# A change to a kernel

A Trainium2 kernel in Tile for eight cores. Each change is traced through the code before it is run; then its result is given, and at the end why.

## The inputs

From the reference program:

~~~python
D_MODEL = 2048
BATCH = 1
SEQ = 512
DEPTH = 1
N_META = 16
GRID_W = 64
Q_BLOCK = 128
HEAD_DIM = 128
MIX_WIDTH = D_MODEL
A_WIDTH = MIX_WIDTH // 2
A_HEADS = A_WIDTH // HEAD_DIM
A_KV_HEADS = 2
A_GROUP = A_HEADS // A_KV_HEADS
B_WIDTH = MIX_WIDTH - A_WIDTH
B_V_DIM = HEAD_DIM
B_QK_DIM = HEAD_DIM // 2
B_HEADS = B_WIDTH // B_V_DIM
ROPE_THETA = 10000.0
NORM_EPS = 1e-6
A_Q_COLS = A_HEADS * HEAD_DIM
A_KV_COLS = A_KV_HEADS * HEAD_DIM
A_GATE_COLS = A_WIDTH
B_QK_COLS = B_HEADS * 2 * B_QK_DIM
B_V_COLS = B_HEADS * B_V_DIM
B_GATE_COLS = B_WIDTH
IN_PROJ_SIZES = (A_Q_COLS, A_KV_COLS, A_KV_COLS, A_GATE_COLS,
                 B_QK_COLS, B_QK_COLS, B_V_COLS, B_GATE_COLS)
IN_PROJ_WIDTH = sum(IN_PROJ_SIZES)
SPLIT_POINTS = tuple(int(c) for c in np.cumsum(IN_PROJ_SIZES)[:-1])
kernel_name = "hybrid_gqa_axial_diffattn_alibi_sandwich"
_drawn_inputs = setup_float32
def setup_float32(seed: int = 0) -> dict:
    key = jax.random.key(0)
    ks = jax.random.split(key, 13)
    f32 = jnp.float32
    return {
        "x": jax.random.normal(ks[0], (BATCH, SEQ, D_MODEL), f32),
        "meta_tokens": jax.random.normal(ks[1], (N_META, D_MODEL), f32),
        "pre_norm_g": 1.0 + 0.02 * jax.random.normal(ks[2], (DEPTH, D_MODEL), f32),
        "w_in": jax.random.normal(ks[3], (DEPTH, D_MODEL, IN_PROJ_WIDTH), f32) * D_MODEL ** -0.5,
        "q_norm_g": 1.0 + 0.02 * jax.random.normal(ks[4], (DEPTH, HEAD_DIM), f32),
        "k_norm_g": 1.0 + 0.02 * jax.random.normal(ks[5], (DEPTH, HEAD_DIM), f32),
        "lambda_q1": 0.1 * jax.random.normal(ks[6], (DEPTH, B_QK_DIM), f32),
        "lambda_k1": 0.1 * jax.random.normal(ks[7], (DEPTH, B_QK_DIM), f32),
        "lambda_q2": 0.1 * jax.random.normal(ks[8], (DEPTH, B_QK_DIM), f32),
        "lambda_k2": 0.1 * jax.random.normal(ks[9], (DEPTH, B_QK_DIM), f32),
        "subln_g": 1.0 + 0.02 * jax.random.normal(ks[10], (DEPTH, B_V_DIM), f32),
        "w_out": jax.random.normal(ks[11], (DEPTH, MIX_WIDTH, D_MODEL), f32) * MIX_WIDTH ** -0.5,
        "post_norm_g": 1.0 + 0.02 * jax.random.normal(ks[12], (DEPTH, D_MODEL), f32),
    }
def setup_float32(seed=0):
    import zlib
    import numpy as np
    out = dict(_drawn_inputs(seed))
    spreads = {}
    factors = {'q_norm_g': 25.986,
     'k_norm_g': 21.807,
     'lambda_q1': 3.014,
     'lambda_k2': 8.0,
     'subln_g': 9.347,
     'post_norm_g': 35.769}
    for name, (base, spread) in spreads.items():
        noise = np.random.default_rng([zlib.crc32(name.encode()), seed]).standard_normal(out[name].shape)
        drawn = base * np.exp(spread * noise) if base else spread * noise
        out[name] = __import__('jax').numpy.asarray(drawn.astype(out[name].dtype))
    for name, factor in factors.items():
        out[name] = (out[name] * factor).astype(out[name].dtype)
    return out
def setup_inputs():
    return {k: jnp.asarray(v).astype(jnp.bfloat16) for k, v in setup_float32(0).items()}
~~~

## The kernel

This version passes the check below.

~~~python
import math
import numpy as np
import concourse.bass as bass
import concourse.tile as tile
from concourse import mybir
from concourse.libnrt import PhysicalAddress, get_dma_mask_from_physical, logical_to_physical_core_id
from concourse.masks import make_identity
BF = mybir.dt.bfloat16
F32 = mybir.dt.float32
ACT = mybir.ActivationFunctionType
ALU = mybir.AluOpType
AX = mybir.AxisListType
G = [list(range(8))]
EPS = 1e-6
D = 2048
KT = 16
NB = 4
TO_ROOT = (3,)
QA, KA, VA, GA, QB, KB, VB, GB = 0, 1024, 1280, 1536, 2560, 3584, 4608, 5632
ORDER = """
kb0:m2 kb1 bias lam1 subs kbm:m1 lamE kTe:A lam2 qb0:m0 kTm vA:A kN qb1 kn qa0:m2 qz:A kR:G S0:s gb0:m0 t00
t10 qa1 e00 e10 S1:s gb1 qs0 t01 qs1 qr0 t11 gb2 e01 rr0 qn0:D e11 rp0:G KX:t1 S2:s qR0:G KXe:A rr1 gb3 t02
t12 qa2:m2 e02 a0 gbE rp1:G qa3 e12 gbM:D a1 gbL QX0:t1 T0:t0 rr2 S3:s gbX Te0:D rp2:G ga0:m1 QXe0:A t03 qs3
qs2 a2 T1:t1 e03 ga1 gbG Te1:A t13 P0:m0 qr1 T2:t1 o20 SA0:s qn1:D or0:A e13 Te2:D N0:m0 qR1:G P1:m2 m0 ga2
nl0 o21 rr3 ea0 rp3:D N1:m0 ga3 a3 nl1 og0 ne1 m1 ne0 T3:t1 ob0 gaE or1:D P2:m0 Te3:D og1 QX1:t0 ea1 gaM:D ob1
P3:m2 rl0 o22 ra0:D sB0 gaL rl1 ra1:D TA0:t1 o23 QXe1:D gaX or3:D SA1:s TAe0:D or2:A og3 gaG N3:m2 og2 PA0:m0
nl3 TA1:t1 ne3 pg0 ob_0:m1 m2 TAe1:A sA0 ob3 m3 ea2 PA1:m0 ob_1:m2 pg1 ea3 rl2 ra2:G N2:m0 oa_0 rl3 nl2 sA1
ra3:D ne2 ob2 TA2:t1 ysq0 TA3:t0 sB1 TAe2:A oa_1 ss0 yp0 TAe3:A PA2:m1 ysq1 PA3:m0 pg2 ss1 ys0 pg3 sA2 ob_2:m1
yp1 yl0 sA3 ys1 yl1 fi0 ob_3:m2 fr0 fi1 fr1 oa_2 oa_3 ysq2 ss2 yp2 ysq3 ss3 yp3 ys2 yl2 fi2 ys3 fr2 yl3 fi3
fr3
"""
def input_shard_spec():
    eight = ("core_a", "core_b", "hbm")
    return {"w_out": (None, None, eight), "post_norm_g": (None, eight), "meta_tokens": (eight, None)}
def rope_tables():
    inv = 10000.0 ** (-np.arange(0, 64, 2, dtype=np.float32) / 64.0)
    t = np.arange(512)
    row = (t // 64).astype(np.float32)[:, None] * inv[None]
    col = (t % 64).astype(np.float32)[:, None] * inv[None]
    ang = np.concatenate([row, col], 1)
    both = np.stack([np.cos(ang), np.sin(ang)], 0).astype(np.float32)
    return both.reshape(2, 4, 128, 64).transpose(2, 0, 1, 3).copy()
def kernel(tc, ins, outs):
    nc = tc.nc
    E = mybir.EngineType
    SYNC = mybir.DependencyInfo(mybir.DependencyClass.Sync, mybir.DependencyReason.DATA)
    def after(a, b):
        tc.add_manual_dep(a.ins, b.ins.name, SYNC, reason="order")
    x = ins["x"][0]
    w = ins["w_in"][0].rearrange("(t p) c -> p t c", p=128)
    w_out = ins["w_out"][0].rearrange("(t p) c -> p t c", p=128)
    out = outs[0][0]
    rope_d = nc.inline_tensor(rope_tables(), name="rope_tab")
    slope_d = nc.inline_tensor(
        (-(2.0 ** -(np.arange(8, dtype=np.float32) + 1.0))).reshape(8, 1).astype(np.float32), name="slope_tab"
    )
    with (
        tc.sbuf_pool(name="c", bufs=1) as cp,
        tc.sbuf_pool(name="wk", bufs=2) as wp,
        tc.sbuf_pool(name="w3", bufs=3) as w3,
        tc.tile_pool(name="tp", bufs=1, space=bass.MemoryType.PSUM) as tpp,
        tc.tile_pool(name="mm", bufs=1, space=bass.MemoryType.PSUM) as mmp,
        tc.tile_pool(name="sp", bufs=1, space=bass.MemoryType.PSUM) as spp,
    ):
        hs = [cp.tile([128, 4, 64], BF, name=f"hs{c}") for c in range(4)]
        hms = cp.tile([128, KT, 2], BF, name="hms")
        hmr = cp.tile([128, 8, KT, 2], BF, name="hmr")
        hc = [cp.tile([128, 4, 512], BF, name=f"hc{c}") for c in range(4)]
        kvm = cp.tile([128, 5, 64], BF, name="kvm")
        kvall = cp.tile([128, 8, 5, 64], BF, name="kvall")
        obs = [cp.tile([128, 2, 128], BF, name=f"obs{b}") for b in range(2)]
        obr = [cp.tile([128, 8, 2, 128], BF, name=f"obr{b}") for b in range(2)]
        oas = [cp.tile([128, 128], BF, name=f"oas{b}") for b in range(NB)]
        oar = [cp.tile([128, 8, 128], BF, name=f"oar{b}") for b in range(NB)]
        sss = [cp.tile([128, 1], F32, name=f"sss{b}") for b in range(NB)]
        ssr = [cp.tile([128, 8, 1], F32, name=f"ssr{b}") for b in range(NB)]
        fs = [cp.tile([128, 256], BF, name=f"fs{b}") for b in range(NB)]
        fr = [cp.tile([128, 8, 256], BF, name=f"fr{b}") for b in range(NB)]
        for b in TO_ROOT:
            nc.vector.memset(fr[b][:], 0.0)
        shared = hc + [hmr, kvall] + obr + oar + ssr + fr
        with (
            tc.manual_schedule(),
            tc.collective(replica_groups=G, shared_outs=[t[:] for t in shared], sems=len(shared) + 1) as cc,
        ):
            kernel_body(nc, tc, cc, ins, after, x, w, w_out, out, rope_d, slope_d, cp, wp, w3, tpp, mmp, spp,
                        hs, hms, hc, hmr, kvm, kvall, obs, obr, oas, oar, sss, ssr, fs, fr)
def kernel_body(nc, tc, cc, ins, after, x, w, w_out, out, rope_d, slope_d, cp, wp, w3, tpp, mmp, spp,
                hs, hms, hc, hmr, kvm, kvall, obs, obr, oas, oar, sss, ssr, fs, fr):
    sem_i = [0]
    local = cc.sems[-1]
    ninc = nc.gpsimd.remote_dma_broadcast_local_sem_inc
    def to_root(dst, src):
        sem = cc.sems[sem_i[0]]
        sem_i[0] += 1
        for arm in tc.SwitchCoreId([mybir.EngineType.Pool], n=128):
            rank = arm.logical % 8
            first = arm.logical - rank
            phys = [logical_to_physical_core_id(first + r, arm.node_id_4) for r in range(8)]
            masks = [get_dma_mask_from_physical(p, phys[0]) for p in phys]
            root = PhysicalAddress.from_phys(phys[0], node_id=arm.node_id_4)
            cc.remote_dma(dst[:, rank], src, remote_sem=sem, pid=root.pnc, routing_id=arm.pa.rid, dma_engine_mask=masks[rank])
            if rank == 0:
                cc.wait_inc(sem, sum(m.bit_count() for m in masks), acquire=[dst])
    def bcast(dst, src, pat):
        sem = cc.sems[sem_i[0]]
        sem_i[0] += 1
        inc = cc.remote_dma_broadcast_einops(dst, src, remote_sem=sem, repeat=pat)
        cc.wait_inc(sem, inc, acquire=[dst])
    nc.scalar.preload_act_table_set("natural_log_exp_and_others")
    wz = cp.tile([128, 512], BF, name="wz")
    nc.vector.memset(wz[:], 0.0)
    def warm(n, cols=512):
        pw = spp.tile([128, 512], F32, name="s")
        for _ in range(n):
            nc.tensor.matmul(pw[:, 0:cols], lhsT=wz[:, 0:128], rhs=wz[:, 0:cols], start=True, stop=True)
    warm(5)
    xs = cp.tile([66, D], BF, name="xs")
    pid = nc.sync.partition_id()
    nc.sync.dma_start(out=xs[0:64, :], in_=x[bass.ds(pid * 64, 64), :])
    nc.scalar.dma_start(out=xs[64:66, :], in_=ins["meta_tokens"][:, :])
    g16 = cp.tile([128, 128], BF, name="g16")
    nc.vector.memset(g16[:], 0.0)
    nc.scalar.dma_start(out=g16[0:16, :], in_=ins["pre_norm_g"][0].rearrange("(t p) -> t p", p=128))
    dpid = nc.vector.partition_id()
    apid = nc.scalar.partition_id()
    wkv = cp.tile([128, KT, 192], BF, name="wkv")
    wq = {n: cp.tile([128, KT, 128], BF, name=f"w{n}") for n in ("kb", "qb", "qa", "gb", "ga")}
    wo = cp.tile([128, KT, 256], BF, name="wo")
    xcol = cp.tile([128, 4, 256], BF, name="xcol")
    kvoff = KA + (pid // 4) * 128 + ((pid // 2) % 2) * 256 + (pid % 2) * 64
    for h in range(2):
        k = slice(8 * h, 8 * h + 8)
        nc.sync.dma_start(out=wkv[:, k, 64:192], in_=w[:, k, bass.ds(VB + pid * 128, 128)])
        nc.sync.dma_start(out=wkv[:, k, 0:64], in_=w[:, k, bass.ds(kvoff, 64)])
    ident = cp.tile([128, 128], BF, name="ident")
    ones = cp.tile([128, 128], BF, name="ones")
    make_identity(nc, ident[:])
    gain = cp.tile([128, 2, 128], BF, name="gain")
    rope = cp.tile([128, 2, 4, 64], F32, name="rope")
    lamv = cp.tile([128, 4, 64], BF, name="lamv")
    subc = cp.tile([128, 1], BF, name="subc")
    slope = cp.tile([128, 1], F32, name="slope")
    pg = cp.tile([128, 256], BF, name="pg")
    mT = cp.tile([128, KT, 128], BF, name="mT")
    nc.gpsimd.memset(mT[:], 0.0)
    nc.gpsimd.memset(ones[:], 1.0)
    epsc = cp.tile([128, 1], F32, name="epsc")
    nc.vector.memset(epsc[:], EPS)
    def rsqrt(dst, src, n):
        t = wp.tile([src.shape[0], src.shape[1]], F32, name="rs_t")
        nc.scalar.activation(t[:], src, ACT.Ln, bias=epsc[0 : src.shape[0], 0:1], scale=1.0 / n)
        nc.scalar.activation(dst, t[:], ACT.Exp, scale=-0.5)
    gT = cp.tile([128, KT], BF, name="gT")
    pt = tpp.tile([128, 128], BF, name="t0")
    nc.tensor.transpose(pt[:], g16[:], ident[:])
    nc.vector.tensor_copy(gT[:], pt[:, 0:KT])
    warm(7)
    ssx = cp.tile([66, 2], F32, name="ssx")
    rx = cp.tile([66, 2], F32, name="rx")
    xq = cp.tile([66, 2, 1024], BF, name="xq")
    nc.scalar.activation(xq[:, 0, :], xs[:, 0:1024], ACT.Square, accum_out=ssx[:, 0:1])
    nc.vector.tensor_tensor_reduce(out=xq[:, 1, :], in0=xs[:, 1024:2048], in1=xs[:, 1024:2048], scale=1.0 / D, scalar=EPS, op0=ALU.mult, op1=ALU.add, accum_out=ssx[:, 1:2])
    nc.scalar.activation(rx[:, 0:1], ssx[:, 0:1], ACT.Ln, bias=ssx[:, 1:2], scale=1.0 / D)
    nc.scalar.activation(rx[:, 1:2], rx[:, 0:1], ACT.Exp, scale=-0.5)
    dh = cp.tile([66, 66], BF, name="dh")
    dl = cp.tile([66, 66], BF, name="dl")
    nc.vector.tensor_scalar(out=dh[:], in0=ident[0:66, 0:66], scalar1=rx[:, 1:2], scalar2=None, op0=ALU.mult)
    nc.vector.scalar_tensor_tensor(out=dl[:], in0=ident[0:66, 0:66], scalar=rx[:, 1:2], in1=dh[:], op0=ALU.mult, op1=ALU.subtract)
    ev = None
    for c in range(4):
        pt = tpp.tile([128, 4, 66], F32, name=f"t{1 - c}") if c < 2 else mmp.tile([128, 4, 66], F32, name=f"m{c - 2}")
        for i in range(4):
            kt = 4 * c + i
            nc.tensor.matmul(pt[:, i, :], lhsT=xs[:, 128 * kt : 128 * kt + 128], rhs=dh[:], start=True, stop=False)
            nc.tensor.matmul(pt[:, i, :], lhsT=xs[:, 128 * kt : 128 * kt + 128], rhs=dl[:], start=False, stop=True)
        ev = nc.vector.tensor_tensor(out=hs[c][:], in0=pt[:, :, 0:64], in1=gT[:, 4 * c : 4 * c + 4].unsqueeze(2).broadcast_to([128, 4, 64]), op=ALU.mult)
        nc.vector.tensor_tensor(out=hms[:, 4 * c : 4 * c + 4, :], in0=pt[:, :, 64:66], in1=gT[:, 4 * c : 4 * c + 4].unsqueeze(2).broadcast_to([128, 4, 2]), op=ALU.mult)
        sem = cc.sems[sem_i[0]]
        sem_i[0] += 1
        inc = 0
        for i in range(4):
            inc += cc.remote_dma_broadcast_einops(hc[c][:, i, :].rearrange("p (r f) -> p r f", r=8), hs[c][:, i, :], remote_sem=sem, repeat="R p f -> S p R f", local_sem=local)
        cc.wait_inc(sem, inc, acquire=[hc[c][:]])
    bcast(hmr[:], hms[:], "R p k f -> S p R k f")
    ld = []
    def load(o, i):
        d = nc.sync.dma_start(out=o, in_=i)
        if len(ld) < 3:
            after(d, ev)
        else:
            after(d, ld[-3])
        ld.append(d)
    load(slope[:], slope_d[bass.ds(pid, 1), 0].partition_broadcast(128))
    load(rope[:], rope_d[:, :, :, :])
    nc.sync.dma_start(out=subc[:], in_=ins["subln_g"][0].rearrange("(p f) -> p f", f=1))
    nc.sync.dma_start(out=pg[:], in_=ins["post_norm_g"][0].partition_broadcast(128))
    for n, o in (("kb", KB), ("qb", QB), ("qa", QA), ("gb", GB), ("ga", GA)):
        for h in range(2):
            k = slice(8 * h, 8 * h + 8)
            load(wq[n][:, k, :], w[:, k, bass.ds(o + pid * 128, 128)])
    for h in range(2):
        load(wo[:, 8 * h : 8 * h + 8, :], w_out[:, 8 * h : 8 * h + 8, :])
    load(xcol[:], x[:, bass.ds(pid * 256, 256)].rearrange("(j p) c -> p j c", p=128))
    nc.gpsimd.dma_start(out=gain[:, 0, :], in_=ins["q_norm_g"][0].partition_broadcast(128))
    nc.gpsimd.dma_start(out=gain[:, 1, :], in_=ins["k_norm_g"][0].partition_broadcast(128))
    for i, n in enumerate(("lambda_q1", "lambda_k1", "lambda_q2", "lambda_k2")):
        nc.gpsimd.dma_start(out=lamv[:, i, :], in_=ins[n][0].partition_broadcast(128))
    dist = cp.tile([128, 912], F32, name="dist")
    biasT = cp.tile([128, 912], F32, name="biasT")
    nc.gpsimd.iota(dist[:], pattern=[[-1, 912]], base=400, channel_multiplier=1, allow_small_or_imprecise_dtypes=True)
    nc.gpsimd.tensor_scalar(out=dist[:], in0=dist[:], scalar1=slope[:, 0:1], scalar2=0.0, op0=ALU.mult, op1=ALU.add)
    cg = cp.tile([128, 2, 4, 128], F32, name="cg")
    sg = cp.tile([128, 2, 4, 128], F32, name="sg")
    gq = cp.tile([128, 2, 128], F32, name="gq")
    gn = cp.tile([128, 2, 128], F32, name="gn")
    sc = (1.0 / math.sqrt(128.0), 1.0)
    for i in range(2):
        nc.gpsimd.tensor_scalar(out=gq[:, i, :], in0=gain[:, i, :], scalar1=sc[i], scalar2=0.0, op0=ALU.mult, op1=ALU.add)
        nc.gpsimd.tensor_scalar(out=gn[:, i, :], in0=gain[:, i, :], scalar1=-sc[i], scalar2=0.0, op0=ALU.mult, op1=ALU.add)
    vB = cp.tile([128, 5, 128], BF, name="vB")
    warm(4, 256)
    kv = spp.tile([128, 3, 512], F32, name="s")
    kvo = [kv[:, j // 2, 192 * (j % 2) : 192 * (j % 2) + 192] for j in range(5)]
    for c in range(4):
        for j in range(4):
            for i in range(4):
                kt = 4 * c + i
                nc.tensor.matmul(kvo[j], lhsT=hc[c][:, i, 128 * j : 128 * j + 128], rhs=wkv[:, kt, :], start=kt == 0 and j % 2 == 0, stop=kt == KT - 1, skip_group_check=True)
    nc.vector.tensor_copy(mT[:, :, 0:16].rearrange("p k (r t) -> p r k t", r=8), hmr[:])
    for i in range(2):
        for a in range(2):
            for b in range(2):
                o = slice(64 * a + 32 * b, 64 * a + 32 * b + 32)
                p = slice(64 * a + 32 * (1 - b), 64 * a + 32 * (1 - b) + 32)
                t = slice(32 * a, 32 * a + 32)
                nc.vector.tensor_tensor(out=cg[:, i, :, o], in0=rope[:, 0, :, t], in1=gq[:, i, o].unsqueeze(1).broadcast_to([128, 4, 32]), op=ALU.mult)
                g_ = gn if b == 0 else gq
                nc.vector.tensor_tensor(out=sg[:, i, :, o], in0=rope[:, 1, :, t], in1=g_[:, i, p].unsqueeze(1).broadcast_to([128, 4, 32]), op=ALU.mult)
    for kt in range(KT):
        nc.tensor.matmul(kvo[4], lhsT=mT[:, kt, :], rhs=wkv[:, kt, :], start=kt == 0, stop=kt == KT - 1, skip_group_check=True)
    for j in range(5):
        nc.scalar.activation(kvm[:, j, :], kvo[j][:, 0:64], ACT.Copy)
    bcast(kvall[:], kvm[:], "R p j f -> S p R j f")
    cc.wait_inc(local, 16 * ninc, acquire_for_writing=[t[:] for t in hs], block_collective=True)
    for j in range(5):
        nc.scalar.activation(vB[:, j, :], kvo[j][:, 64:192], ACT.Copy)
    task = {}
    def step(f):
        task[f.__name__] = f
        return f
    def steps(names, f):
        for i, n in enumerate(names):
            task[n] = lambda *args, i=i: f(i, *args)
    eng = {"D": nc.vector, "G": nc.gpsimd}
    def rope_apply(on, dst, src, which, j0):
        e = eng[on]
        n = src.shape[1]
        u = wp.tile([128, 4, 128], F32, name="ru")
        v = wp.tile([128, 4, 128], F32, name="rv")
        e.tensor_tensor(out=u[:, 0:n], in0=src, in1=cg[:, which, j0 : j0 + n], op=ALU.mult)
        s4 = src.rearrange("p j (a b c) -> p (j a) b c", a=2, b=2)
        v4 = v[:, 0:n].rearrange("p j (a b c) -> p (j a) b c", a=2, b=2)
        g4 = sg[:, which, j0 : j0 + n].rearrange("p j (a b c) -> p (j a) b c", a=2, b=2)
        for i in range(2):
            e.tensor_tensor(out=v4[:, :, i, :], in0=s4[:, :, 1 - i, :], in1=g4[:, :, i, :], op=ALU.mult)
        e.tensor_tensor(out=dst, in0=u[:, 0:n], in1=v[:, 0:n], op=ALU.add)
    def copy(on, dst, src):
        if on == "A":
            nc.scalar.activation(dst, src, ACT.Copy)
        else:
            eng[on].tensor_copy(dst, src)
    pst = {}
    def channels(n, kts):
        for kt in kts:
            nc.tensor.matmul(pst[n][:], lhsT=wq[n][:, kt, :], rhs=hc[kt // 4][:, kt % 4, :], start=kt == 0, stop=kt == KT - 1)
    kT = cp.tile([128, 528], BF, name="kT")
    dots = cp.tile([128, 2], F32, name="dots")
    lamj = cp.tile([128, 2, 64], F32, name="lamj")
    elam = cp.tile([128, 2], F32, name="elam")
    nlam = cp.tile([128, 1], F32, name="nlam")
    subs = cp.tile([128, 1], F32, name="subs")
    kTm2 = cp.tile([128, 16], BF, name="kTm2")
    nc.gpsimd.memset(kTm2[0:64, :], 0.0)
    @step
    def kb0(m):
        pst["kb"] = mmp.tile([128, 512], F32, name=m)
        channels("kb", range(8))
    @step
    def kb1():
        channels("kb", range(8, KT))
    @step
    def kbm(m):
        pm = pst["kbm"] = mmp.tile([128, 16], F32, name=m)
        for kt in range(KT):
            nc.tensor.matmul(pm[:], lhsT=wq["kb"][:, kt, :], rhs=mT[:, kt, 0:16], start=kt == 0, stop=kt == KT - 1)
    @step
    def kTe(on):
        copy(on, kT[:, 16:528], pst["kb"][:])
    @step
    def kTm():
        nc.vector.tensor_copy(kT[0:64, 0:16], pst["kbm"][0:64, :])
        nc.vector.tensor_copy(kTm2[64:128, :], pst["kbm"][64:128, :])
    @step
    def bias():
        nc.vector.scalar_tensor_tensor(out=biasT[:], in0=dist[:], scalar=-1.0, in1=dist[:], op0=ALU.mult, op1=ALU.min)
    @step
    def lam1():
        for i in range(2):
            nc.vector.tensor_tensor_reduce(out=lamj[:, i, :], in0=lamv[:, 2 * i, :], in1=lamv[:, 2 * i + 1, :], scale=1.0, scalar=0.0, op0=ALU.mult, op1=ALU.add, accum_out=dots[:, i : i + 1])
    @step
    def lamE():
        nc.scalar.activation(elam[:], dots[:], ACT.Exp)
    @step
    def lam2():
        nc.vector.scalar_tensor_tensor(out=nlam[:], in0=elam[:, 1:2], scalar=-0.2, in1=elam[:, 0:1], op0=ALU.add, op1=ALU.subtract)
    def subs_():
        nc.vector.tensor_scalar(out=subs[:], in0=subc[:], scalar1=0.8, scalar2=None, op0=ALU.mult)
    task["subs"] = subs_
    qT = cp.tile([128, 512], BF, name="qT")
    @step
    def qb0(m):
        pst["qb"] = mmp.tile([128, 512], F32, name=m)
        channels("qb", range(8))
    @step
    def qb1():
        channels("qb", range(8, KT))
    @step
    def qz(on):
        if on == "A":
            nc.scalar.activation(qT[:], pst["qb"][:], ACT.Copy, scale=0.125)
        else:
            nc.vector.tensor_scalar(out=qT[:], in0=pst["qb"][:], scalar1=0.125, scalar2=None, op0=ALU.mult)
    kaT = cp.tile([128, 528], BF, name="kaT")
    vA = cp.tile([128, 5, 128], BF, name="vA")
    kss = cp.tile([128, 5], F32, name="kss")
    krr = cp.tile([128, 5], F32, name="krr")
    kn = cp.tile([128, 5, 128], F32, name="kn")
    kr = cp.tile([128, 5, 128], BF, name="kr")
    gpid = nc.gpsimd.partition_id() if "vA:G" in ORDER else None
    def va_prep(on):
        g4 = ((gpid if on == "G" else apid) // 4) * 4
        for i in range(2):
            copy(on, vA[:, :, 64 * i : 64 * i + 64], kvall[:, bass.ds(g4 + 2 + i, 1), :, :].rearrange("p o j f -> p (o j) f"))
    def ka_norm():
        g4 = (apid // 4) * 4
        for j in range(5):
            ksq = wp.tile([128, 2, 64], F32, name="ksq")
            nc.scalar.activation(ksq[:], kvall[:, bass.ds(g4, 2), j, :], ACT.Square, accum_out=kss[:, j : j + 1])
        rsqrt(krr[:], kss[:], 128.0)
    def ka_mul():
        d4 = (dpid // 4) * 4
        for i in range(2):
            nc.vector.tensor_tensor(
                out=kn[:, :, 64 * i : 64 * i + 64],
                in0=kvall[:, bass.ds(d4 + i, 1), :, :].rearrange("p o j f -> p (o j) f"),
                in1=krr[:].unsqueeze(2).broadcast_to([128, 5, 64]),
                op=ALU.mult,
            )
    def ka_rope(on):
        rope_apply(on, kr[:, 0:4, :], kn[:, 0:4, :], 1, 0)
        eng[on].tensor_tensor(out=kr[:, 4, :], in0=kn[:, 4, :], in1=gq[:, 1, :], op=ALU.mult)
    @step
    def KX(t):
        pt = pst["KX"] = tpp.tile([128, 5, 128], BF, name=t)
        for j in range(5):
            nc.tensor.transpose(pt[:, j, :], kr[:, j, :], ident[:])
    @step
    def KXe(on):
        pt = pst["KX"]
        copy(on, kaT[:, 16:528].rearrange("p (j t) -> p j t", j=4), pt[:, 0:4, :])
        copy(on, kaT[:, 0:16], pt[:, 4, 0:16])
    task.update(vA=va_prep, kN=ka_norm, kn=ka_mul, kR=ka_rope)
    qaT = cp.tile([128, 512], BF, name="qaT")
    qss = cp.tile([128, 4], F32, name="qss")
    qrr = cp.tile([128, 4], F32, name="qrr")
    qn = cp.tile([128, 4, 128], F32, name="qn")
    qr = cp.tile([128, 4, 128], BF, name="qr")
    def qa_pass(j, m=None):
        if j % 2 == 0:
            pst["qa", j // 2] = mmp.tile([128, 2, 128], F32, name=m)
        for kt in range(KT):
            nc.tensor.matmul(pst["qa", j // 2][:, j % 2, :], lhsT=hc[kt // 4][:, kt % 4, 128 * j : 128 * j + 128], rhs=wq["qa"][:, kt, :], start=kt == 0, stop=kt == KT - 1)
    def qa_sq(j):
        qsq = wp.tile([128, 128], F32, name="qsq")
        nc.scalar.activation(qsq[:], pst["qa", j // 2][:, j % 2, :], ACT.Square, accum_out=qss[:, j : j + 1])
    steps(["qa0", "qa1", "qa2", "qa3"], qa_pass)
    steps(["qs0", "qs1", "qs2", "qs3"], qa_sq)
    def qa_rsqrt(h):
        rsqrt(qrr[:, 2 * h : 2 * h + 2], qss[:, 2 * h : 2 * h + 2], 128.0)
    def qa_norm(h, on):
        j = slice(2 * h, 2 * h + 2)
        if on == "A":
            for i in range(2):
                nc.scalar.activation(qn[:, 2 * h + i, :], pst["qa", h][:, i, :], ACT.Copy, scale=qrr[:, 2 * h + i : 2 * h + i + 1])
            return
        nc.vector.tensor_tensor(out=qn[:, j], in0=pst["qa", h][:], in1=qrr[:, j].unsqueeze(2).broadcast_to([128, 2, 128]), op=ALU.mult)
    def qa_rope(h, on):
        j = slice(2 * h, 2 * h + 2)
        rope_apply(on, qr[:, j], qn[:, j], 0, 2 * h)
    def qa_xpose(h, t):
        pt = pst["QX", h] = tpp.tile([128, 2, 128], BF, name=t)
        for j in range(2):
            nc.tensor.transpose(pt[:, j, :], qr[:, 2 * h + j, :], ident[:])
    def qa_evac(h, on):
        copy(on, qaT[:, 256 * h : 256 * h + 256].rearrange("p (j t) -> p j t", j=2), pst["QX", h][:])
    steps(["qr0", "qr1"], qa_rsqrt)
    steps(["qn0", "qn1"], qa_norm)
    steps(["qR0", "qR1"], qa_rope)
    steps(["QX0", "QX1"], qa_xpose)
    steps(["QXe0", "QXe1"], qa_evac)
    gate = {n: cp.tile([128, 512], BF, name=f"gate_{n}") for n in ("gb", "ga")}
    ge = {n: cp.tile([128, 512], F32, name=f"ge_{n}") for n in ("gb", "ga")}
    def gate_tasks(n):
        e = ge[n]
        def piece(i, m=None):
            if i == 0:
                pst[n] = mmp.tile([128, 512], F32, name=m)
            channels(n, range(4 * i, 4 * i + 4))
        def last():
            if n == "gb":
                nc.vector.scalar_tensor_tensor(out=gate[n][:], in0=pst[n][:], scalar=subs[:, 0:1], in1=e[:], op0=ALU.mult, op1=ALU.mult)
            else:
                nc.vector.tensor_tensor(out=gate[n][:], in0=pst[n][:], in1=e[:], op=ALU.mult)
        steps([f"{n}{i}" for i in range(4)], piece)
        task[n + "E"] = lambda: nc.scalar.activation(e[:], pst[n][:], ACT.Exp, scale=-1.0)
        task[n + "M"] = lambda on: eng[on].tensor_scalar(out=e[:], in0=e[:], scalar1=1.0e30, scalar2=1.0, op0=ALU.min, op1=ALU.add)
        task[n + "L"] = lambda: nc.scalar.activation(e[:], e[:], ACT.Ln)
        task[n + "X"] = lambda: nc.scalar.activation(e[:], e[:], ACT.Exp, scale=-1.0)
        task[n + "G"] = last
    gate_tasks("gb")
    gate_tasks("ga")
    def xp(t, a):
        pt = tpp.tile([128, 5, 128], BF, name=t)
        nc.tensor.transpose(pt[:, 4, :], a[:, 0:128], ident[:])
        for i in range(4):
            nc.tensor.transpose(pt[:, i, :], a[:, 16 + 128 * i : 144 + 128 * i], ident[:])
        return pt
    def pv(m, aT, v):
        po = mmp.tile([128, 128], F32, name=m)
        for t in range(5):
            nc.tensor.matmul(po[:], lhsT=v[:, t, :], rhs=aT[:, t, :], start=t == 0, stop=t == 4)
        return po
    def score(s, q0, k0, q1, k1, q, km):
        nc.tensor.matmul(s[:, 1008:1024], lhsT=q, rhs=km[:], start=True, stop=True, skip_group_check=True)
        nc.tensor.matmul(s[:, 0:512], lhsT=q0, rhs=k0[:, 0:512], start=True, stop=True)
        nc.tensor.matmul(s[:, 1024:1536], lhsT=q1, rhs=k1[:, 16:528], start=True, stop=True)
        nc.tensor.matmul(s[:, 512:528], lhsT=q0, rhs=k0[:, 512:528], start=True, stop=True, skip_group_check=True)
    def blk(b):
        return slice(128 * b, 128 * b + 128)
    def b_block(b):
        st = {}
        def scores(s):
            st["s"] = spp.tile([128, 1536], F32, name="s")
            score(st["s"], qT[0:64, blk(b)], kT[0:64], qT[64:128, blk(b)], kT[64:128], qT[:, blk(b)], kTm2)
            st["nm"] = w3.tile([128, 2], F32, name="nm")
            st["l"] = w3.tile([128, 2], F32, name="l")
            st["sb"] = [wp.tile([128, 528], F32, name=f"sb{i}") for i in range(2)]
        def biased(i):
            nc.vector.tensor_tensor_reduce(out=st["sb"][i][:], in0=st["s"][:, 1008 * i : 1008 * i + 528], in1=biasT[:, 384 - 128 * b : 912 - 128 * b], scale=-1.0, scalar=3.0e38, op0=ALU.add, op1=ALU.min, accum_out=st["nm"][:, i : i + 1])
        def expo(i):
            st["p", i] = w3.tile([128, 528], BF, name=f"p{i}")
            nc.scalar.activation(st["p", i][:], st["sb"][i][:], ACT.Exp, bias=st["nm"][:, i : i + 1], scale=-1.0, accum_out=st["l"][:, i : i + 1])
        def recips():
            st["rl"] = w3.tile([128, 2], F32, name="rl")
            st["c2"] = w3.tile([128, 1], F32, name="c2")
            nc.vector.reciprocal(st["rl"][:], st["l"][:])
            nc.vector.tensor_scalar(out=st["c2"][:], in0=st["rl"][:, 1:2], scalar1=nlam[:, 0:1], scalar2=None, op0=ALU.mult)
        def weights(on):
            eng[on].tensor_scalar(out=st["p", 0][:], in0=st["p", 0][:], scalar1=st["rl"][:, 0:1], scalar2=0.0, op0=ALU.mult, op1=ALU.add)
        def combine():
            st["a"] = w3.tile([128, 528], BF, name="a")
            nc.vector.scalar_tensor_tensor(out=st["a"][:], in0=st["p", 1][:], scalar=st["c2"][:, 0:1], in1=st["p", 0][:], op0=ALU.mult, op1=ALU.add)
        def xpose(t):
            st["pt"] = xp(t, st["a"])
        def xevac(on):
            st["aT"] = w3.tile([128, 5, 128], BF, name="aT")
            copy(on, st["aT"][:], st["pt"][:])
        def values(m):
            st["po"] = pv(m, st["aT"], vB)
        o2 = cp.tile([128, 128], BF, name=f"o2{b}")
        oraw = cp.tile([128, 128], F32, name=f"oraw{b}")
        lno = cp.tile([128, 128], F32, name=f"lno{b}")
        def sumsq(m):
            st["pss"] = mmp.tile([128, 128], F32, name=m)
            nc.tensor.matmul(st["pss"][:], lhsT=ones[:], rhs=o2[:], start=True, stop=True)
        B = str(b)
        task["S" + B] = scores
        task["t0" + B] = lambda: biased(0)
        task["t1" + B] = lambda: biased(1)
        task["e0" + B] = lambda: expo(0)
        task["e1" + B] = lambda: expo(1)
        task["rr" + B] = recips
        task["rp" + B] = weights
        task["a" + B] = combine
        task["T" + B] = xpose
        task["Te" + B] = xevac
        task["P" + B] = values
        task["o2" + B] = lambda: nc.scalar.activation(o2[:], st["po"][:], ACT.Square)
        task["or" + B] = lambda on: copy(on, oraw[:], st["po"][:])
        task["N" + B] = sumsq
        task["nl" + B] = lambda: nc.scalar.activation(lno[:], st["pss"][:], ACT.Ln, bias=epsc[:, 0:1], scale=1.0 / 128.0)
        task["ne" + B] = lambda: nc.scalar.activation(lno[:], lno[:], ACT.Exp, scale=-0.5)
        task["og" + B] = lambda: nc.gpsimd.tensor_tensor(out=oraw[:], in0=oraw[:], in1=gate["gb"][:, blk(b)], op=ALU.mult)
        task["ob" + B] = lambda: nc.gpsimd.tensor_tensor(out=obs[b // 2][:, b % 2, :], in0=oraw[:], in1=lno[:], op=ALU.mult)
    for b in range(NB):
        b_block(b)
    steps(["sB0", "sB1"], lambda h: bcast(obr[h][:], obs[h][:], "R p h q -> S p R h q"))
    sas = {}
    def a_scores(h, s):
        sas[h] = spp.tile([128, 1536], F32, name="s")
        q1 = qaT[:, blk(2 * h + 1)]
        score(sas[h], qaT[:, blk(2 * h)], kaT, q1, kaT, q1, kaT[:, 0:16])
    steps(["SA0", "SA1"], a_scores)
    def a_block(b):
        st = {}
        def src():
            return sas[b // 2][:, 1008 * (b % 2) : 1008 * (b % 2) + 528]
        def rowmax():
            st["nm"] = w3.tile([128, 1], F32, name="nma")
            nc.vector.tensor_reduce(out=st["nm"][:], in_=src(), axis=AX.X, op=ALU.max, negate=True)
        def expo():
            st["l"] = w3.tile([128, 1], F32, name="la")
            st["p"] = w3.tile([128, 528], BF, name="pa")
            nc.scalar.activation(st["p"][:], src(), ACT.Exp, bias=st["nm"][:, 0:1], accum_out=st["l"][:])
        def recip():
            st["rl"] = w3.tile([128, 1], F32, name="rla")
            nc.vector.reciprocal(st["rl"][:], st["l"][:])
        def weights(on):
            eng[on].tensor_scalar(out=st["p"][:], in0=st["p"][:], scalar1=st["rl"][:, 0:1], scalar2=0.0, op0=ALU.mult, op1=ALU.add)
        def xpose(t):
            st["pt"] = xp(t, st["p"])
        def xevac(on):
            st["aT"] = w3.tile([128, 5, 128], BF, name="aT")
            copy(on, st["aT"][:], st["pt"][:])
        def values(m):
            st["po"] = pv(m, st["aT"], vA)
        B = str(b)
        task["m" + B] = rowmax
        task["ea" + B] = expo
        task["rl" + B] = recip
        task["ra" + B] = weights
        task["TA" + B] = xpose
        task["TAe" + B] = xevac
        task["PA" + B] = values
        task["pg" + B] = lambda: nc.vector.tensor_tensor(out=oas[b][:], in0=st["po"][:], in1=gate["ga"][:, blk(b)], op=ALU.mult)
        task["sA" + B] = lambda: bcast(oar[b][:], oas[b][:], "R p q -> S p R q")
    for b in range(NB):
        a_block(b)
    def out_block(b):
        st = {}
        def heads_b(m):
            st["py"] = mmp.tile([128, 256], F32, name=m)[:]
            for r in range(8):
                nc.tensor.matmul(st["py"], lhsT=obr[b // 2][:, r, b % 2, :], rhs=wo[:, 8 + r, :], start=r == 0, stop=False, skip_group_check=True)
        def heads_a():
            for r in range(8):
                nc.tensor.matmul(st["py"], lhsT=oar[b][:, r, :], rhs=wo[:, r, :], start=False, stop=r == 7, skip_group_check=True)
        def sumsq():
            ysq = wp.tile([128, 256], F32, name="ysq")
            nc.scalar.activation(ysq[:], st["py"], ACT.Square, accum_out=sss[b][:])
        yp = cp.tile([128, 256], F32, name=f"yp{b}")
        yss = cp.tile([128, 1], F32, name=f"yss{b}")
        yr = cp.tile([128, 1], F32, name=f"yr{b}")
        def store():
            if b in TO_ROOT:
                to_root(fr[b][:], fs[b][:])
            else:
                bcast(fr[b][:], fs[b][:], "R p f -> S p R f")
            nc.sync.dma_start(out=out[blk(b), :], in_=fr[b][:].rearrange("p r f -> p (r f)"))
        B = str(b)
        task["ob_" + B] = heads_b
        task["oa_" + B] = heads_a
        task["ysq" + B] = sumsq
        task["yp" + B] = lambda: nc.vector.tensor_tensor(out=yp[:], in0=st["py"], in1=pg[:], op=ALU.mult)
        task["ss" + B] = lambda: bcast(ssr[b][:], sss[b][:], "R p f -> S p R f")
        task["ys" + B] = lambda: nc.vector.tensor_reduce(out=yss[:], in_=ssr[b][:, :, 0], axis=AX.X, op=ALU.add)
        task["yl" + B] = lambda: rsqrt(yr[:], yss[:], float(D))
        task["fi" + B] = lambda: nc.vector.scalar_tensor_tensor(out=fs[b][:], in0=yp[:], scalar=yr[:, 0:1], in1=xcol[:, b, :], op0=ALU.mult, op1=ALU.add)
        task["fr" + B] = store
    for b in range(NB):
        out_block(b)
    for word in ORDER.split():
        name, *args = word.split(":")
        task[name](*args)
~~~

## The check

Each version is built for the chip and then run in the instruction-level simulator with its race detector on. The run must end, and the outputs must be finite and agree with the reference within bounds. A version can fail by a data race, a semaphore race, a deadlock, NaN or inf, wrong values, a read of memory that it has not written, or a refusal by the build. The simulator fills memory that was never written with NaN and refuses most reads of bytes that still belong to an earlier tile. Tile gives a tile its slot at its first write; tiles of one tag take their slots in the order in which the code first writes them, while other ready work may be reordered; a deadlock over slots is found when the kernel is built.

## Change 1, to the kernel above

~~~diff
--- before.py
+++ after.py
@@ -15,18 +15,18 @@
 D = 2048
 KT = 16
 NB = 4
-TO_ROOT = (3,)
+TO_ROOT = (0, 1, 2, 3,)
 QA, KA, VA, GA, QB, KB, VB, GB = 0, 1024, 1280, 1536, 2560, 3584, 4608, 5632
 ORDER = """
-kb0:m2 kb1 bias lam1 subs kbm:m1 lamE kTe:A lam2 qb0:m0 kTm vA:A kN qb1 kn qa0:m2 qz:A kR:G S0:s gb0:m0 t00
-t10 qa1 e00 e10 S1:s gb1 qs0 t01 qs1 qr0 t11 gb2 e01 rr0 qn0:D e11 rp0:G KX:t1 S2:s qR0:G KXe:A rr1 gb3 t02
-t12 qa2:m2 e02 a0 gbE rp1:G qa3 e12 gbM:D a1 gbL QX0:t1 T0:t0 rr2 S3:s gbX Te0:D rp2:G ga0:m1 QXe0:A t03 qs3
-qs2 a2 T1:t1 e03 ga1 gbG Te1:A t13 P0:m0 qr1 T2:t1 o20 SA0:s qn1:D or0:A e13 Te2:D N0:m0 qR1:G P1:m2 m0 ga2
-nl0 o21 rr3 ea0 rp3:D N1:m0 ga3 a3 nl1 og0 ne1 m1 ne0 T3:t1 ob0 gaE or1:D P2:m0 Te3:D og1 QX1:t0 ea1 gaM:D ob1
-P3:m2 rl0 o22 ra0:D sB0 gaL rl1 ra1:D TA0:t1 o23 QXe1:D gaX or3:D SA1:s TAe0:D or2:A og3 gaG N3:m2 og2 PA0:m0
-nl3 TA1:t1 ne3 pg0 ob_0:m1 m2 TAe1:A sA0 ob3 m3 ea2 PA1:m0 ob_1:m2 pg1 ea3 rl2 ra2:G N2:m0 oa_0 rl3 nl2 sA1
-ra3:D ne2 ob2 TA2:t1 ysq0 TA3:t0 sB1 TAe2:A oa_1 ss0 yp0 TAe3:A PA2:m1 ysq1 PA3:m0 pg2 ss1 ys0 pg3 sA2 ob_2:m1
-yp1 yl0 sA3 ys1 yl1 fi0 ob_3:m2 fr0 fi1 fr1 oa_2 oa_3 ysq2 ss2 yp2 ysq3 ss3 yp3 ys2 yl2 fi2 ys3 fr2 yl3 fi3
+kb0:m2 kb1 bias lam1 subs kbm:m1 lamE kTe:A lam2 qb0:m0 kTm vA:A kN qb1 kn qa0:m2 qz:A kR:G S0:s qa1 t00 t10
+gb0:m0 e00 qs0 qs1 S1:s e10 gb1 t01 qr0 t11 gb2 e01 rr0 e11 qn0:D rp0:G KX:t1 S2:s qR0:G KXe:A rr1 gb3 t02 t12
+qa2:m2 e02 a0 gbE rp1:G QX0:t1 qa3 e12 gbM:D a1 gbL T0:t0 rr2 S3:s gbX Te0:D rp2:G ga0:m1 qs3 t03 QXe0:A qs2
+a2 T1:t1 e03 ga1 gbG Te1:A t13 P0:m0 qr1 T2:t1 o20 SA0:s qn1:D or0:A e13 Te2:D N0:m0 qR1:G P1:m2 m0 ga2 nl0
+o21 rr3 ea0 rp3:D N1:m0 ga3 a3 nl1 og0 ne1 m1 ne0 T3:t1 ob0 gaE or1:D P2:m0 Te3:D og1 QX1:t0 ea1 gaM:D ob1
+P3:m2 rl0 ra0:D gaL sB0 rl1 ra1:D TA0:t1 o22 o23 QXe1:D gaX or3:D SA1:s TAe0:D or2:A og3 N3:m2 gaG TA1:t0 og2
+nl3 PA0:m0 TAe1:A m2 ob_0:m2 ne3 m3 ea2 ob3 PA1:m1 pg0 pg1 ea3 sA0 ob_1:m0 rl2 ra2:G rl3 N2:m1 sA1 ra3:D
+TA2:t0 nl2 oa_0 ne2 TAe2:D ob2 sB1 oa_1 ysq0 ss0 yp0 PA2:m1 ysq1 TA3:t0 pg2 ss1 yp1 sA2 ob_2:m2 ys0 TAe3:D yl0
+ys1 yl1 PA3:m0 fi0 oa_2 pg3 fr0 fi1 sA3 fr1 ob_3:m0 ysq2 ss2 yp2 oa_3 ys2 yl2 ysq3 fi2 ss3 yp3 fr2 ys3 yl3 fi3
 fr3
 """
 def input_shard_spec():
@@ -76,8 +76,6 @@
         ssr = [cp.tile([128, 8, 1], F32, name=f"ssr{b}") for b in range(NB)]
         fs = [cp.tile([128, 256], BF, name=f"fs{b}") for b in range(NB)]
         fr = [cp.tile([128, 8, 256], BF, name=f"fr{b}") for b in range(NB)]
-        for b in TO_ROOT:
-            nc.vector.memset(fr[b][:], 0.0)
         shared = hc + [hmr, kvall] + obr + oar + ssr + fr
         with (
             tc.manual_schedule(),
~~~

### Trace

1. The diff, hunk by hunk.
 - `TO_ROOT` goes from `(3,)` to `(0, 1, 2, 3,)`. This moves `fr0`, `fr1` and `fr2` from `bcast` to `to_root`, touching `fs[b]`, `fr[b]` and one semaphore each.
 - `ORDER` is rewritten. It touches the PSUM tags `t0`, `t1`, `m0`, `m1`, `m2`, `s`, the rings in `wp` and `w3`, and the engines of some copies (`TAe2:D`, `TAe3:D`, `TA1:t0`, `TA2:t0`, `PA1:m1`, `N2:m1`).
 - The loop `for b in TO_ROOT: nc.vector.memset(fr[b][:], 0.0)` is removed. It touches `fr`, shape [128, 8, 256] BF, on every core.

2. Semaphore count. `shared` holds 4 `hc`, `hmr`, `kvall`, 2 `obr`, 4 `oar`, 4 `ssr`, 4 `fr` = 20, plus one local. Both `bcast` and `to_root` take exactly one `cc.sems[sem_i[0]]`, so 20 indices (0 to 19) are used and index 20 is `local`. The new order permutes which transfer gets which index, identically on all cores because `ORDER` is one list. No two destination buffers share a semaphore.

3. Can the root's wait be met early or never? Each rank sends `cc.remote_dma(dst[:, rank], ..., dma_engine_mask=masks[rank])`, and rank 0 waits for `sum(m.bit_count() for m in masks)`. All eight ranks, rank 0 included, add their share to one semaphore, so the total is the full sum and block b's eight slices have landed. With four blocks there are four separate semaphores. The wait closes on core 0.

4. PSUM tag `s`, one slot. The sequence is S0, t00 t10, S1, t01 t11, S2, t02 t12, S3, t03 t13, SA0, m0 ea0 m1 ea1, SA1, m2 ea2 m3 ea3. Each new first write stands after the last reader of the previous tile: `t13 P0:m0 ... SA0:s`, and `ea1 ... SA1:s`. No cycle.

5. PSUM tag `m2`: kb (`kTe`), qa pair 0 (`qn0:D`), qa2/qa3 (`qn1:D`), P1 (`o21`, `or1:D`), P3 (`o23`, `or3:D`), N3 (`nl3`), `ob_0:m2` (`ysq0`, `yp0`), `ob_2:m2`. The middle trip reads `o22 o23 QXe1:D gaX or3:D ... N3:m2 ... nl3 PA0:m0 TAe1:A m2 ob_0:m2`, so `nl3` precedes `ob_0`. The last trip reads `yp0 PA2:m1 ... ob_2:m2`. Closed.

6. PSUM tag `m0`: qb (`qz`), gb (`gbG`), P0 (`o20`, `or0`), N0 (`nl0`), N1 (`nl1`), P2 (`o22`, `or2:A`), PA0 (`pg0`), `ob_1:m0` (`ysq1`, `yp1`), PA3 (`pg3`), `ob_3:m0`. `gbG Te1:A t13 P0:m0`, `pg0 pg1 ea3 sA0 ob_1:m0`, `yp1 ... PA3:m0` and `pg3 ... ob_3:m0` all stand the right way round.
 Tag `m1`: kbm (`kTm`), ga (`gaG`), PA1 (`pg1`), N2 (`nl2`), PA2 (`pg2`). `gaG` precedes `PA1:m1`, `pg1` precedes `N2:m1`, and `nl2` precedes `PA2:m1`. Closed.

7. PSUM tags `t0`/`t1`. On `t0`: T0 (`Te0`), QX1 (`QXe1:D`), TA1 (`TAe1:A`), TA2 (`TAe2:D`), TA3 (`TAe3:D`). On `t1`: KX (`KXe`), QX0 (`QXe0:A`), T1 (`Te1`), T2 (`Te2`), T3 (`Te3`), TA0. `QXe1:D ... TA1:t0`, `TAe2:D ... TA3:t0` and `QXe0:A qs2 a2 T1:t1` are in order. The new evacuations of TA2 and TA3 run on VectorE, which may read PSUM, and write bf16 to SBUF; both are legal.

8. Producers before consumers for moved words. `qa1` now precedes `qs0 qs1`, and both precede `qr0`, which reads `qss[:, 0:2]`. `QX0:t1` stands after `qR0:G`. `qs3` and `qs2` precede `qr1`. `sB0` follows `ob0`, `ob1`; `sB1` follows `ob3`, `ob2`; `ob_2` follows `sB1`. `oa_0` follows `sA0`, `oa_1` follows `sA1`, `oa_2` follows `sA2`, `oa_3` follows `sA3`. `gaL` still follows `gaM`, and `gaX` follows `gaL`. `ra2:G` precedes `TA2`. All hold.

9. Rings of three in `w3`: `aT` at TAe3 needs PA0 done, and `PA0:m0` is far earlier. `pa` at ea3 needs TA0 done, which is earlier. `p0` at e03 needs a0 and `a` at a3 needs T0; both are earlier. Ring of two `sb0` at t02 needs e00: earlier. No slot deadlock.

10. The accumulation groups. `ob_b` opens with `start=r == 0` and `oa_b` continues with `start=False` in the same tile. Between `ob_1:m0` and `oa_1` the other matmuls go to N2 on `m1` and transposes on `t0`; two live tiles are in different banks. Nothing clears the group's written-bits in between.

11. The removed memset: who writes `fr[b]` on a core other than the root? The remaining writers are `cc.remote_dma(dst[:, rank], src, ..., pid=root.pnc, ...)`, whose destination is physical core `phys[0]` only. Ranks 1 to 7 issue a send and receive nothing, and only `if rank == 0` waits. No other line writes `fr`: the tile is created in `cp` under its own name, and listing it in `shared` is no printed write.

12. Who reads `fr[b]` there? `store()` ends with `nc.sync.dma_start(out=out[blk(b), :], in_=fr[b][:].rearrange("p r f -> p (r f)"))`, outside the `SwitchCoreId` arms and outside any `if rank == 0`. All eight cores execute it. For b = 0 on rank 1, the source is 128 × 2048 bf16 = 4096 bytes per partition, none written. Formerly block 3 on such a core held the memset's zeros, and blocks 0 to 2 held the broadcast. Now all four blocks are unwritten on seven cores.

13. Could the check overlook those cores? Zeros in block 3 on ranks 1 to 7 were accepted before, so those values are evidently not compared there. Yet the check names a read of unwritten memory as a fault in itself, apart from values, and the DMA performs that read. Never-written bytes hold NaN in the simulator. Whether a plain copy on an unchecked core is flagged is not printed; that leaves some room for a pass.

14. Weighing. Order, slots, banks and semaphores close in steps 2 to 10. The one fault is in steps 11 and 12: on seven of eight cores `fr0` issues a DMA from `fr[0]` that nothing has written, on every schedule. It is expected first at `fr0`, as a read of never-written memory.

Verdict before the run: it reads memory that it has not written, or goes out of bounds (chance of passing: 17 in 100).

### Result

The version read memory that it had not written, or went out of bounds.

~~~text
concourse.bass_interp.WorkerFailure: Worker process crashed during simulation: 2 (exit code 1), 3 (exit code 1), 4 (exit code 1), 5 (exit code 1), 6 (exit code 1), 7 (exit code 1), 8 (exit code 1)
Worker 2 raised RuntimeError: Attempt to read data for sbuf tensor fr0_148 (id: 42) accessed memory that's uninitialized
(The other workers' errors are in this exception's `raised`, and on stderr.)
~~~

## Trying a fix

Steps 11 and 12 already found this fault. The message's `fr0_148` is `fr[0]`; it is named for worker 2, and workers 2 to 8 crashed, which fits the seven ranks that receive nothing. The repair must give `fr[b]` a local first write for every `b` in `TO_ROOT`, before the collective opens.

~~~diff
--- before.py
+++ after.py
@@ -77,4 +77,6 @@
         fs = [cp.tile([128, 256], BF, name=f"fs{b}") for b in range(NB)]
         fr = [cp.tile([128, 8, 256], BF, name=f"fr{b}") for b in range(NB)]
+        for b in TO_ROOT:
+            nc.vector.memset(fr[b][:], 0.0)
         shared = hc + [hmr, kvall] + obr + oar + ssr + fr
         with (
~~~

The memset writes all 2048 columns of `fr[0]` to `fr[3]` on every core, so each store reads written bytes. It stands before `tc.collective`, where the memset of `fr[3]` stood in the passing kernel, so the peers' writes stay ordered after it. No space is added. What remains is that seven cores now store zeros in blocks 0 to 2 also, and that the rewritten `ORDER` may hide a slot deadlock or a race that the crash came before. Chance of passing: 85 in 100.

The patched version passed the check.

The pass confirms that the missing local write was the fault. The memset cures the unwritten read but puts back the removed loop, now for four blocks, and the seven cores then store zeros, not the result; not run on a chip. "The repair must give `fr[b]` a local first write" is too strong: a store kept to the root would also remove the read, but it would leave `out` unwritten on the other cores, and it is untested. "May hide a slot deadlock" is false: such a deadlock is found at the build, and simulation had begun.

## Why change 1 failed

The SBUF bytes that a `dma_start` reads on a core must have been written on that core first, whether or not its result is compared; the rule comes from the message and the check. In the passing kernel the broadcast filled blocks 0 to 2 on every core, and the memset covered block 3 off the root.

On a chip the seven cores would copy leftover SBUF bytes into their own `out`. The root's 8 slices still arrive.

The trace in hindsight. Steps 11 and 12 decided it: no writer of `fr[b]` off the root, and a store that all cores execute.

Four steps are wrong in a detail, and the conclusions drawn from them hold. Step 1 lists `TA1:t0`, `TA2:t0`, `PA1:m1` and `N2:m1` under the engines of copies; they are changes of PSUM tag. Step 4 gives `m2 ea2 m3 ea3`, where `ORDER` has `m2`, `m3`, `ea2`, `ea3`; all four still read the tile of SA1. Step 10 leaves out `oa_0`, whose matmuls on `m2` also stand between `ob_1:m0` and `oa_1`; they go to another bank. Step 11 says that only rank 0 waits. In `to_root`, `cc.wait_inc` only announces a count, and the store stands after the join, where the other arms are padded up to the root's count; the padding writes no byte of `fr`.

The result settles step 13's open doubt: a plain copy from unwritten SBUF is refused on the seven other cores. Its remark that block 3's zeros were not compared rests on the earlier pass, not on a printed line. The patched version passed with zeros in all four blocks there, which supports that remark. The failing version was built and began to run, so it had no slot deadlock, as steps 4 to 7 and 9 say. The failing run did not test the rest of steps 2 to 10 to the end, but the patched version keeps the same `ORDER`, and it passed.

To carry over. When a buffer changes from broadcast to a send to one root, or its initial write goes, check who still writes it on every other core that reads it, before that read.
